# Rescheduling of the attention loop: logit lookahead, output-projection fillers, the split of the first output weight unit, and the release of the convolution operands

A Trainium2 kernel in raw Bass, reviewed for correctness before it was run.

## The reference

~~~python
import jax, jax.numpy as jnp
from jax import lax
import numpy as np
D_MODEL = 1024
BATCH = 1
SEQ = 512
DEPTH = 1
DEC_BATCH = 8
DEC_SEQ = 16
PAST_LEN = 256
CHUNK = 64
D_MIX = D_MODEL
D_CONV = D_MIX // 2
CONV_W = 3
N_HEADS = 8
HEAD_DIM = (D_MIX - D_CONV) // N_HEADS
N_KV_HEADS = 2
GROUP = N_HEADS // N_KV_HEADS
ROT_DIM = HEAD_DIM // 4
ROPE_THETA = 500000.0
N_IDX_HEADS = 8
IDX_DIM = 64
IDX_ROT_DIM = IDX_DIM // 4
TOP_K = 256
Q_BLOCK = 128
D_FF = 2816
EPS = 1e-6
SPLITS = (D_CONV, D_CONV, D_CONV,
          N_HEADS * HEAD_DIM, N_KV_HEADS * HEAD_DIM, N_KV_HEADS * HEAD_DIM,
          N_IDX_HEADS * IDX_DIM, IDX_DIM, N_IDX_HEADS)
D_IN = sum(SPLITS)
SPLIT_POINTS = tuple(int(s) for s in np.cumsum(SPLITS)[:-1])
kernel_name = 'hybrid_conv_dsa_macaron_stream_step'
def rmsnorm(x, g):
    xf = x.astype(jnp.float32)
    y = xf * lax.rsqrt(jnp.mean(xf * xf, axis=-1, keepdims=True) + EPS)
    return (y * g.astype(jnp.float32)).astype(x.dtype)
def swiglu(x, w_gate, w_up, w_down):
    return (jax.nn.silu(x @ w_gate) * (x @ w_up)) @ w_down
def rope_partial(x, pos, rot):
    half = rot // 2
    inv = ROPE_THETA ** (-jnp.arange(half, dtype=jnp.float32) * (2.0 / rot))
    ang = pos.astype(jnp.float32)[:, None] * inv[None, :]
    cos = jnp.cos(ang)[None, :, None, :]
    sin = jnp.sin(ang)[None, :, None, :]
    xr = x[..., :rot].astype(jnp.float32)
    x1, x2 = xr[..., :half], xr[..., half:]
    xr = jnp.concatenate([x1 * cos - x2 * sin, x1 * sin + x2 * cos], axis=-1).astype(x.dtype)
    return jnp.concatenate([xr, x[..., rot:]], axis=-1)
def dsa_attention(q, q_idx, w_idx, k, v, k_idx, q_pos, n_sel):
    B, T = q.shape[0], q.shape[1]
    S = k.shape[1]
    qb = Q_BLOCK if T % Q_BLOCK == 0 else T
    nb = T // qb
    key_pos = jnp.arange(S)
    def blocks(a):
        return jnp.moveaxis(a.reshape((B, nb, qb) + a.shape[2:]), 1, 0)
    def one_block(args):
        qq, qi, wi, pp = args
        limit = (pp // CHUNK + 1) * CHUNK
        adm = key_pos[None, :] < limit[:, None]
        dots = jnp.einsum('bthd,bsd->bths', qi.astype(jnp.float32), k_idx.astype(jnp.float32)) * (IDX_DIM ** -0.5)
        score = jnp.einsum('bths,bth->bts', jax.nn.relu(dots), wi.astype(jnp.float32))
        score = jnp.where(adm[None], score, -jnp.inf)
        _, sel = lax.top_k(score, n_sel)
        valid = sel < limit[None, :, None]
        k_sel = jax.vmap(lambda kb, ib: kb[ib])(k, sel)
        v_sel = jax.vmap(lambda vb, ib: vb[ib])(v, sel)
        qg = qq.reshape(B, qb, N_KV_HEADS, GROUP, HEAD_DIM)
        logits = jnp.einsum('btkgd,btnkd->btkgn', qg, k_sel).astype(jnp.float32) * (HEAD_DIM ** -0.5)
        logits = jnp.where(valid[:, :, None, None, :], logits, -jnp.inf)
        p = jax.nn.softmax(logits, axis=-1).astype(v.dtype)
        o = jnp.einsum('btkgn,btnkd->btkgd', p, v_sel)
        return o.reshape(B, qb, N_HEADS * HEAD_DIM)
    out = lax.map(one_block, (blocks(q), blocks(q_idx), blocks(w_idx), q_pos.reshape(nb, qb)))
    return jnp.moveaxis(out, 0, 1).reshape(B, T, N_HEADS * HEAD_DIM)
def trunk_layer(x, pos, k_past, v_past, idxk_past, conv_prev,
                ffn1_norm, ffn1_w_gate, ffn1_w_up, ffn1_w_down,
                mix_norm, w_in, conv_w, q_norm, k_norm, idx_k_norm, w_out,
                ffn2_norm, ffn2_w_gate, ffn2_w_up, ffn2_w_down):
    B, T, _ = x.shape
    x = x + 0.5 * swiglu(rmsnorm(x, ffn1_norm), ffn1_w_gate, ffn1_w_up, ffn1_w_down)
    h = rmsnorm(x, mix_norm)
    z = h @ w_in
    gb, gc, xv, q, k, v, qi, ki, wi = jnp.split(z, SPLIT_POINTS, axis=-1)
    u = gc * xv
    up = jnp.concatenate([conv_prev.astype(u.dtype), u], axis=1)
    conv = sum(up[:, j:j + T] * conv_w[j] for j in range(CONV_W))
    conv_out = gb * conv
    conv_state = up[:, up.shape[1] - (CONV_W - 1):]
    q = rope_partial(rmsnorm(q.reshape(B, T, N_HEADS, HEAD_DIM), q_norm), pos, ROT_DIM)
    k = rope_partial(rmsnorm(k.reshape(B, T, N_KV_HEADS, HEAD_DIM), k_norm), pos, ROT_DIM)
    v = v.reshape(B, T, N_KV_HEADS, HEAD_DIM)
    qi = rope_partial(qi.reshape(B, T, N_IDX_HEADS, IDX_DIM), pos, IDX_ROT_DIM)
    ki = rope_partial(rmsnorm(ki, idx_k_norm)[:, :, None, :], pos, IDX_ROT_DIM)[:, :, 0]
    wi = wi * (N_IDX_HEADS ** -0.5)
    k_all = jnp.concatenate([k_past.astype(k.dtype), k], axis=1)
    v_all = jnp.concatenate([v_past.astype(v.dtype), v], axis=1)
    ki_all = jnp.concatenate([idxk_past.astype(ki.dtype), ki], axis=1)
    L = k_all.shape[1]
    n_sel = max(1, min(TOP_K, L // 4))
    attn = dsa_attention(q, qi, wi, k_all, v_all, ki_all, pos, n_sel)
    x = x + jnp.concatenate([conv_out, attn], axis=-1) @ w_out
    x = x + 0.5 * swiglu(rmsnorm(x, ffn2_norm), ffn2_w_gate, ffn2_w_up, ffn2_w_down)
    return x, k, v, ki, conv_state
def setup_inputs(seed: int = 0) -> dict:
    key = jax.random.key(seed)
    ks = jax.random.split(key, 24)
    f32 = jnp.float32
    nrm = lambda k, shape, s: jax.random.normal(k, shape, f32) * s
    gain = lambda k, n: 1.0 + nrm(k, (DEPTH, n), 0.02)
    return {
        'x_prompt': nrm(ks[0], (BATCH, SEQ, D_MODEL), 1.0),
        'x_sample': nrm(ks[1], (DEC_BATCH, DEC_SEQ, D_MODEL), 1.0),
        'cache_k': nrm(ks[2], (DEPTH, DEC_BATCH, PAST_LEN, N_KV_HEADS, HEAD_DIM), 1.0),
        'cache_v': nrm(ks[3], (DEPTH, DEC_BATCH, PAST_LEN, N_KV_HEADS, HEAD_DIM), 1.0),
        'cache_idx_k': nrm(ks[4], (DEPTH, DEC_BATCH, PAST_LEN, IDX_DIM), 1.0),
        'state_conv': nrm(ks[5], (DEPTH, DEC_BATCH, CONV_W - 1, D_CONV), 0.5),
        'ffn1_norm': gain(ks[6], D_MODEL),
        'ffn1_w_gate': nrm(ks[7], (DEPTH, D_MODEL, D_FF), D_MODEL ** -0.5),
        'ffn1_w_up': nrm(ks[8], (DEPTH, D_MODEL, D_FF), D_MODEL ** -0.5),
        'ffn1_w_down': nrm(ks[9], (DEPTH, D_FF, D_MODEL), D_FF ** -0.5),
        'mix_norm': gain(ks[10], D_MODEL),
        'w_in': nrm(ks[11], (DEPTH, D_MODEL, D_IN), D_MODEL ** -0.5),
        'conv_w': nrm(ks[12], (DEPTH, CONV_W, D_CONV), CONV_W ** -0.5),
        'q_norm': gain(ks[13], HEAD_DIM),
        'k_norm': gain(ks[14], HEAD_DIM),
        'idx_k_norm': gain(ks[15], IDX_DIM),
        'w_out': nrm(ks[16], (DEPTH, D_MIX, D_MODEL), D_MIX ** -0.5),
        'ffn2_norm': gain(ks[17], D_MODEL),
        'ffn2_w_gate': nrm(ks[18], (DEPTH, D_MODEL, D_FF), D_MODEL ** -0.5),
        'ffn2_w_up': nrm(ks[19], (DEPTH, D_MODEL, D_FF), D_MODEL ** -0.5),
        'ffn2_w_down': nrm(ks[20], (DEPTH, D_FF, D_MODEL), D_FF ** -0.5),
    }
def reference(x_prompt, x_sample, cache_k, cache_v, cache_idx_k, state_conv,
              ffn1_norm, ffn1_w_gate, ffn1_w_up, ffn1_w_down,
              mix_norm, w_in, conv_w, q_norm, k_norm, idx_k_norm, w_out,
              ffn2_norm, ffn2_w_gate, ffn2_w_up, ffn2_w_down):
    Bp, Tp = x_prompt.shape[0], x_prompt.shape[1]
    Bs, Ts = x_sample.shape[0], x_sample.shape[1]
    past = cache_k.shape[2]
    pos_p = jnp.arange(Tp)
    pos_s = past + jnp.arange(Ts)
    dt = x_prompt.dtype
    empty_kv = jnp.zeros((Bp, 0, N_KV_HEADS, HEAD_DIM), dt)
    empty_ik = jnp.zeros((Bp, 0, IDX_DIM), dt)
    zero_conv = jnp.zeros((Bp, CONV_W - 1, D_CONV), dt)
    hp, hs = x_prompt, x_sample
    kp_l, vp_l, ip_l, cp_l, ks_l, vs_l, is_l, cs_l = [], [], [], [], [], [], [], []
    for l in range(DEPTH):
        w = (ffn1_norm[l], ffn1_w_gate[l], ffn1_w_up[l], ffn1_w_down[l],
             mix_norm[l], w_in[l], conv_w[l], q_norm[l], k_norm[l], idx_k_norm[l], w_out[l],
             ffn2_norm[l], ffn2_w_gate[l], ffn2_w_up[l], ffn2_w_down[l])
        hp, kp, vp, ip, cp = trunk_layer(hp, pos_p, empty_kv, empty_kv, empty_ik, zero_conv, *w)
        hs, ks_, vs, is_, cs = trunk_layer(hs, pos_s, cache_k[l], cache_v[l], cache_idx_k[l], state_conv[l], *w)
        kp_l.append(kp); vp_l.append(vp); ip_l.append(ip); cp_l.append(cp)
        ks_l.append(ks_); vs_l.append(vs); is_l.append(is_); cs_l.append(cs)
    k_prompt = jnp.stack(kp_l); v_prompt = jnp.stack(vp_l)
    idx_k_prompt = jnp.stack(ip_l); conv_prompt = jnp.stack(cp_l)
    k_sample = jnp.stack(ks_l); v_sample = jnp.stack(vs_l)
    idx_k_sample = jnp.stack(is_l); conv_sample = jnp.stack(cs_l)
    return (hp, hs, k_prompt, v_prompt, idx_k_prompt, conv_prompt, k_sample, v_sample, idx_k_sample, conv_sample)
_drawn_inputs = setup_inputs
def setup_inputs(seed=0):
    import zlib
    import numpy as np
    out = dict(_drawn_inputs(seed))
    spreads = {}
    factors = {'ffn1_norm': 3.549,
     'q_norm': 25.371,
     'k_norm': 8.607,
     'idx_k_norm': 3.037,
     'ffn2_norm': 8.0}
    for name, (base, spread) in spreads.items():
        noise = np.random.default_rng([zlib.crc32(name.encode()), seed]).standard_normal(out[name].shape)
        drawn = base * np.exp(spread * noise) if base else spread * noise
        out[name] = __import__('jax').numpy.asarray(drawn.astype(out[name].dtype))
    for name, factor in factors.items():
        out[name] = (out[name] * factor).astype(out[name].dtype)
    return out
~~~

## The kernel before

This version passed the check below.

Parts that the change does not touch are left out, as marked.

~~~python
from contextlib import ExitStack
import numpy as np
import concourse.bass as bass
from concourse import mybir
F32 = mybir.dt.float32
F32R = mybir.dt.float32r
BF16 = mybir.dt.bfloat16
ALU = mybir.AluOpType
ACT = mybir.ActivationFunctionType
AX = mybir.AxisListType
P = 128
D = 1024
C = D // P
F = 2816
NF = F // P
SEQ, NB, NT, PAST = 512, 8, 16, 256
TOK = SEQ + NB * NT
TT = TOK // P
HALF = TOK // 2
HD = 64
NG = 4
ROT = 8
KP = 128
KD = 68
PAD = 4
EPS = 1e-6
SD = PAST + P
TAKEN = -3.4e38
NEVER = -3.0e38
OFF = -1.0e30
MASKED = 1.0e30
BIG = 3.0e38
GU = NF
PLAIN = 4
PAIRS = (NF - PLAIN) // 2
SETS = 2 * PAIRS
TAIL = 16
REST_ORDER = ((0, 1, 2), (2, 0, 1))
REST, DSETS = 6, 8
DN = REST + DSETS
ALL_SETS = SETS + DSETS
Q4 = 4 * P
UF = GU + DN
OPERAND_ORDER = (tuple(range(7)), (1, 3, 2, 0, 4, 5, 6), (0, 4, 1, 2, 3, 5, 6))
U_TOK, U_CONV, U_OUT, U_FFN2 = UF, UF + 6, UF + 12, UF + 16
TOK_N = (420, 420, 512)
NJ = TT * len(TOK_N)
TOK_BANKS = (0, 1, 2, 3, 4, 5, 0, 1, 2, 3, 7, 0, 1, 2, 3)
X_PARTS = ((0, 1), (1, 2), (2, 3), (3, 4), (4, 6), (6, 8))
W_CHUNKS = ((0, 1), (1, 2), (2, 4), (4, 6), (6, 8))
WARM_UP = 16
NPROJ, NOUT = 12, 8
def trunk(nc, xt, gu1, dn1, gu2, dn2, wtok, wconv, wout, small, gains, kcache, vcache, ikcache,
          conv_past, tables, bf_tables, x_keep, y_out, k_out, v_out, ik_out, conv_out):
    with ExitStack() as ctx:
        def sb(name, shape, dt=F32):
            return ctx.enter_context(nc.sbuf_tensor(name, shape, dt))
        def sem(name):
            return ctx.enter_context(nc.semaphore(name))
        ps = ctx.enter_context(nc.psum_tensor("ps", [P, 8, 512], F32))
        with ExitStack() as operands_scope:
            xr = operands_scope.enter_context(nc.sbuf_tensor("xr", [P, C, TOK], F32R))
        x = sb("x", [P, C, TOK])
        with ExitStack() as operands_scope:
            xh = operands_scope.enter_context(nc.sbuf_tensor("xh", [P, C, TOK], F32R))
            xl = operands_scope.enter_context(nc.sbuf_tensor("xl", [P, C, TOK], F32R))
            ht = operands_scope.enter_context(nc.sbuf_tensor("ht", [P, 6 * TOK], F32R))
# ... lines 68 to 96 left out
        with ExitStack() as ffn_scope:
            fs = lambda name, shape, dt=F32: ffn_scope.enter_context(nc.sbuf_tensor(name, shape, dt))
            with ExitStack() as sums_scope:
                xd = sums_scope.enter_context(nc.sbuf_tensor("xd", [P, 5, 2, 2 * TOK], F32))
            xs = fs("xs", [P, 5, 2, 2 * TOK], F32R)
            sums = fs("sums", [P, 2 * Q4])
            with ExitStack() as quart_scope:
                quart_r = quart_scope.enter_context(nc.sbuf_tensor("quart_r", [P, 4, HALF], F32R))
# ... lines 105 to 150 left out
        masks = {t: mask[:, a:a + width[t]] for t, a in mask_at.items()}
        x_in = [sem(f"x_in{i}") for i in range(len(X_PARTS))]
        consts_in = sem("consts_in")
        ones_set = sem("ones_set")
        small_in = sem("small_in")
        raw_in = [sem("raw_in0"), sem("raw_in1")]
        part_in = [sem(f"part_in{i}") for i in range(len(W_CHUNKS) + 1)]
        part_hi = sem("part_hi")
        quarter_lo = sem("quarter_lo")
# ... lines 160 to 185 left out
        var_ready = sem("var_ready")
        rstd_ready = sem("rstd_ready")
        diag_ready = sem("diag_ready")
        bcast_done = sem("bcast_done")
        rbc_ready = sem("rbc_ready")
        glu_g_ready = sem("glu_g_ready")
        glu_free = sem("glu_free")
        tanh_ready = sem("tanh_ready")
        glu_m_ready = sem("glu_m_ready")
        hid_ready = sem("hid_ready")
        hh_ready = sem("hh_ready")
        hl_ready = sem("hl_ready")
        rest_added = sem("rest_added")
        snap_added = sem("snap_added")
        set_added = sem("set_added")
        tok_job = sem("tok_job")
        tok_evac = sem("tok_evac")
        proj_job = sem("proj_job")
        proj_evac = sem("proj_evac")
        bank_full = {b: sem(f"bank{b}_full") for b in range(4, 8)}
        bank_free = {b: sem(f"bank{b}_free") for b in range(4, 8)}
        ikc_in = sem("ikc_in")
        kc_in = sem("kc_in")
        vc_in = sem("vc_in")
        dchain = sem("vector_chain")
        pchain = sem("gpsimd_chain")
        ki_ss_ready = sem("ki_ss_ready")
        k_ss_ready = sem("k_ss_ready")
        q_ss_ready = sem("q_ss_ready")
        head_rs_ready = sem("head_rs_ready")
        q_squared = sem("q_squared")
        ki_ready = sem("ki_ready")
        qi_ready = sem("qi_ready")
        k_ready = sem("k_ready")
        q_ready = sem("q_ready")
        wfold_ready = sem("wfold_ready")
        relu_used = sem("relu_used")
# ... lines 223 to 244 left out
        WITHOUT_PART = (12, 20, 28, 36)
        DOT_TILES = (3, 2)
        ATT_TILES = (3, 4, 2, 1, 0)
        ITEMS = [(t, n) for t in ATT_TILES for n in range(8)]
# ... lines 249 to 251 left out
        for n, (t, h) in enumerate([(t, h) for t in DOT_TILES for h in range(8)]):
            place(("dot", t, h), 4 + n % 2)
        for b in range(NB):
            place(("dot", 4, b), 4 + b % 3)
        place("decsum", 7)
        for h in range(8):
            place(("dot", 1, h), 4 + h % 2)
        for n, job in enumerate(["tk0", "tk1", "tq0", "tq1", "tq2", "tq3", "tq4"]):
            place(job, 4 + n % 2)
        for n, item in enumerate(ITEMS):
            place(("logit", n), 4 + n % 2)
            if n == turned_with(n):
                place(("turn", n), 6)
            if item[1] == 7:
                place(("pv", item[0]), 7)
        def parts_by(n):
            if n < 8:
                return 4 * (n + 1)
            return 32 + n - 8 - sum(m <= n for m in WITHOUT_PART)
        def jobs_by(n):
            parts = parts_by(n)
            return 8 + parts // 8 if parts <= 32 else 12 + (parts - 32) // 4
        def item_of(job):
            return next(n for n in range(len(ITEMS)) if jobs_by(n) > job)
        PROJ_SPLITS = {0: U_CONV + 5, item_of(9): U_OUT}
        QUARTERS = {14 + q: (U_OUT + 1, q) for q in range(4)}
        QUARTERS |= {item_of(15) + 1 + n: (U_OUT + 2, q) for q, n in enumerate((0, 1, 2, 6))}
        CONV_QUARTERS = (0, 1, 3, 5)
        GPSIMD_FROM = 12
        def issued_by(n):
            return min(n + 3 if n < 15 else 19 if n == 15 else n + 5, len(ITEMS))
        TOK_OUTS = (2, 4, 6, 7)
        ROUNDS = {4: {0: 1, 1: 2, 2: 2, 3: 1, 4: 2, 5: 1},
                  2: {5: 1, 6: 2, 7: 1, 10: 1, 11: 1, 12: 1, 13: 1},
                  1: {n: 1 for n in (0, 1, 3, 5, 6, 7, 8, 9, 12, 13, 14, 15, 16, 17, 18, 19)}}
        CONV_SPLITS = {8: (0,), 9: (1,), 10: (2,), 11: (3,)}
        def x_part(c):
            return next(i for i, (a, b) in enumerate(X_PARTS) if a <= c < b)
        def load_x(eng, i):
            a, b = X_PARTS[i]
            eng.dma_start(x[:, a:b, :], xt[:, a:b, :]).then_inc(x_in[i], 16)
        def quarter(buf, U, q):
            return buf[:, U % 2, 512 * q:512 * (q + 1)]
        def w_part(c):
            return next(i for i, (a, b) in enumerate(W_CHUNKS) if a <= c < b)
        def chunk_cols(flat, i):
            a, b = W_CHUNKS[i]
            return flat.rearrange("p (m n) -> p m n", m=2)[:, :, P * a:P * b]
        def quarters_before(U):
            return 3 * (0 if U == U_CONV else U - U_OUT)
        def first_part(buf, i):
            return chunk_cols(buf[:, 0, :], i)
        def load_part(eng, src, i):
            eng.dma_start(first_part(raw, i), chunk_cols(src, i)).then_inc(part_in[i], 16)
        def wait_bank_free(eng, job):
            b, k = bank_use[job]
            if k:
                eng.wait_ge(bank_free[b], k)
        def wait_bank_full(eng, job):
            b, k = bank_use[job]
            eng.wait_ge(bank_full[b], k + 1)
        def wait_bank_read(eng, job):
            b, k = bank_use[job]
            eng.wait_ge(bank_free[b], k + 1)
        def bank(job):
            return bank_use[job][0]
        def wait_unit_used(eng, U):
            if U < U_TOK:
                eng.wait_ge(unit_done, U + 1)
            elif U < U_CONV:
                eng.wait_ge(tok_job, 5 * (U - U_TOK) + 5)
            elif U < U_OUT:
                eng.wait_ge(proj_job, 2 * (U - U_CONV) + 2)
            else:
                eng.wait_ge(proj_job, NPROJ + 4 * (U - U_OUT) + 4)
        def turned_bank(t):
            if t == 4:
# ... lines 329 to 337 left out
        def turned(n):
            t, m = ITEMS[n]
            if t == 1:
                return zq[:, (0, 3)[m // 4] + m // 2 % 2, :]
# ... lines 342 to 344 left out
        def turned_pair(n, r, k):
            t, m = ITEMS[n]
            if t == 1:
                return wt_pair[m // 4][:, :, 256 * r + P * k:256 * r + P * (k + 1)]
# ... lines 349 to 351 left out
        def nth_of_kind(n):
            return sum((t == 4) == (ITEMS[n][0] == 4) for t, m in ITEMS[:n])
        def attended(buf, t):
            if t == 4:
                return buf[:, 4:8, SEQ:TOK].rearrange("p g (b t) -> p b g t", b=NB)
            return buf[:, 4:8, t * P:(t + 1) * P]
        def operand(i, part, phase=0):
            if 1 <= i <= 3 or phase != 1 and i < 5:
                return xs[:, i, part, :].rearrange("p (c t) -> p c t", c=4)
            if phase == 0:
# ... lines 362 to 383 left out
        X_SOURCE = (quadrant(0, 0), quadrant(1, 0),
# ... lines 385 to 387 left out
        H_SOURCE = (None,
# ... lines 389 to 393 left out
        RING = (0, 1, 2, 3, 4, 6, 5)
        W_PARTS = ((0, 2), (2, 4), (6, 7), (4, 6))
# ... lines 396 to 410 left out
        def unit_n(U):
            return 4 * TOK_N[(U - U_TOK) // 2] if U < U_CONV else 2048
        block = ctx.enter_context(nc.Block())
        @block.sync
        def _(sp):
# ... lines 416 to 419 left out
            def ffn(k, gu, dn, kept):
# ... lines 421 to 436 left out
                else:
                    for s in range(2):
                        load(base + s, s, gu[s], 2048)
                    for c in range(C):
                        sp.wait_ge(proj_evac, NPROJ + NOUT + c + 1)
                        sp.dma_start(kept[:, c, :], x[:, c, :]).then_inc(x_kept, 16)
                with sp.Fori(1, PLAIN // 2 + 1) as i:
# ... lines 444 to 465 left out
            ffn(0, gu1, dn1, xt)
            for n, U in enumerate(range(U_TOK, U_CONV)):
                load(U, U % 2, wtok[n, :, 0:unit_n(U)], unit_n(U))
            for n, U in enumerate(range(U_CONV, U_OUT)):
                load(U, U % 2, wconv[n], 2048)
            for n, U in enumerate(range(U_OUT, U_FFN2)):
                load(U, U % 2, wout[n], 2048)
            sp.wait_ge(k_ready, 1)
# ... lines 474 to 490 left out
        def _(pe):
# ... lines 492 to 551 left out
            def product(slot, i, fresh, acc, last=True, phase=0):
                out, ah, al = ps[:, 4 * slot + acc, 0:HALF], wh_flat, wl_flat
                bh, bl, at = operand(i, 0, phase), operand(i, 1, phase), Q4 * RING[i]
                for c in range(4):
                    w = slice(at + P * c, at + P * (c + 1))
                    mm = partial(out, ah[:, w], al[:, w], bh[:, c, :], bl[:, c, :], fresh and c == 0, last and c == 3)
                return mm
            def set_unit(k, p, slot, first=False):
                g = ALL_SETS * k + 2 * p + slot
                U = U_FFN2 * k + PLAIN + 2 * p + slot
# ... lines 562 to 631 left out
            def rest_unit(slot, n, first, last, bank_waits):
# ... lines 633 to 635 left out
                for f, j in order:
                    if first and f == 0:
                        pe.wait_ge(*bank_waits[j])
                    mm = token_halves((2 * j, 2 * j + 1), weight(wh, slot, 4 * f + j),
                                      weight(wl, slot, 4 * f + j),
                                      rest_operand(n, 0)[:, f * TOK:(f + 1) * TOK],
                                      rest_operand(n, 1)[:, f * TOK:(f + 1) * TOK],
                                      first and f == 0, last and f == 1)
                    if last and f == 1 and j < 3:
                        mm.then_inc(down_done, 1)
                mm.then_inc(unit_done, 1)
            def ffn(k):
# ... lines 648 to 650 left out
                else:
                    pe.wait_ge(lo_ready, base + 1)
                    for part, (cs, m) in enumerate((cs, m) for cs in (range(0, 4), range(4, 8)) for m in range(2)):
                        if cs[0] == 0:
                            pe.wait_ge(proj_evac, NPROJ + 2 * NOUT - 1 + m)
                        for c in cs:
                            if m == 0:
                                pe.wait_ge(xh_ready, C * stage + c + 1)
                                pe.wait_ge(xl_ready, C * stage + c + 1)
                            if part == 3 and c == 6:
                                broadcast_rstd(stage)
                            mm = glu_part(0, m, c)
                            if part == 2 and c == 5:
                                column_sums(stage)
                    mm.then_inc(unit_done, 1)
                pe.wait_ge(*((lo_ready, base + 2) if k else (part_lo, 5)))
                for c in range(C):
                    if k == 0 and c == 3:
                        column_sums(stage)
                    if k == 0 and c == 6:
                        broadcast_rstd(stage)
                    glu_part(1, 0, c)
# ... lines 673 to 701 left out
            def tok_part(g, half, t, i):
                U, J = U_TOK + 2 * g + half, TT * g + t
# ... lines 704 to 712 left out
            def tok_unit(g, half, tiles=range(TT)):
                pe.wait_ge(lo_ready, U_TOK + 2 * g + half + 1)
                for t in tiles:
                    bank_, J = TOK_BANKS[TT * g + t], TT * g + t
                    if half == 0 and bank_ in TOK_BANKS[:J]:
                        pe.wait_ge(tok_evac, J - TOK_BANKS[:J][::-1].index(bank_))
                    tok_half(g, half, t)
# ... lines 720 to 737 left out
                    pe.matmul(ps[r:r + HD, bank(job), 0:PAST], q, ikct[r:r + HD, b, :], start=True, stop=True)
                    mm = pe.matmul(ps[r:r + HD, bank(job), PAST:SD], q, kit[r:r + HD, SEQ:TOK],
                                   start=True, stop=True)
                mm.then_inc(bank_full[bank(job)], 1)
            def sum_heads(b):
                wait_bank_read(pe, ("dot", 4, b))
                if b == 0:
                    pe.wait_ge(tok_evac, NJ)
                mm = pe.matmul(ps[:, bank("decsum"), 0:SD], spread[:, 112 - NT * b:240 - NT * b],
                               rp[:, b % 2, 0:SD], start=(b == 0), stop=(b == NB - 1))
                mm.then_inc(dec_relu_used, 1)
                if b == NB - 1:
                    pe.matmul(ps[:, bank("decsum"), SD:SD + 1], ident, ones[:, 0:1], start=True, stop=True)\
                        .then_inc(bank_full[bank("decsum")], 1)
            def proj_part(b, c):
                U = U_CONV + b // 2 if b < NPROJ else U_OUT + (b - NPROJ) // 4
                if c == 0:
                    pe.wait_ge(lo_ready, U + 1)
                    if U in (U_CONV, U_OUT + 1, U_OUT + 2):
                        pe.wait_ge(quarter_lo, quarters_before(U) + 3)
                    if b < 2:
                        pe.wait_ge(tok_evac, NJ - TOK_BANKS[::-1].index(2 * b + 1))
                    else:
                        pe.wait_ge(proj_evac, b - 1)
                banks = (2 * (b % 2), 2 * (b % 2) + 1)
                if b < NPROJ:
                    i, chunk, last = 8 * (b % 2) + c, c, c == C - 1
                else:
                    i, chunk, last = 4 * c + (b - NPROJ) % 4, 4 * ((b - NPROJ) // NOUT) + c, c == 3
                mm = token_halves(banks, weight(wh, U % 2, i), weight(wl, U % 2, i), xh[:, chunk, :],
                                  xl[:, chunk, :], c == 0, last)
                if last:
                    mm.then_inc(proj_job, 1)
            def proj(b):
                for c in range(C if b < NPROJ else 4):
                    proj_part(b, c)
            def logits_sample(n):
                t, m = ITEMS[n]
                job = ("logit", n)
                pe.wait_ge(mask_ready, ATT_TILES.index(t) + 1)
                wait_bank_free(pe, job)
                pe.matmul(ps[:, bank(job), 0:width[t]], bft[:, m, :], masks[t], start=True, stop=False)
                for r in (0, HD):
                    q = q_all[r:r + HD, 4 * SEQ + m * HD:4 * SEQ + (m + 1) * HD]
                    pe.matmul(ps[r:r + HD, bank(job), 0:PAST], q, kct[r:r + HD, m, :],
                              start=False, stop=False)
                    mm = pe.matmul(ps[r:r + HD, bank(job), PAST:SD], q, kt[r:r + HD, SEQ:TOK],
                                   start=False, stop=True)
                mm.then_inc(bank_full[bank(job)], 1)
            def logits_pair(n):
                t, m = ITEMS[n]
                for k in (n, n + 1):
                    wait_bank_free(pe, ("logit", k))
                for k in (n, n + 1):
                    r = HD * (k % 2)
                    pe.matmul(ps[:, bank(("logit", k)), 0:width[t]], qt[r:r + HD, m // 2, t * P:(t + 1) * P],
                              kt[r:r + HD, 0:width[t]], start=True, stop=True)\
                        .then_inc(bank_full[bank(("logit", k))], 1)
            def logits(n):
                if n >= len(ITEMS):
                    return
                if ITEMS[n][0] == 4:
                    logits_sample(n)
                elif n % 2 == 0:
                    logits_pair(n)
            def turn_weights(n):
                pe.wait_ge(p_sample_ready if ITEMS[n][0] == 4 else p_ready, nth_of_kind(n) + 1)
                first = n if n < 24 else n - 1 if n < 32 else n - 3
                turn_token_tile(("turn", n), [weights(i)[:, k * P:(k + 1) * P] for i in range(first, n + 1)
                                              for k in range(width[ITEMS[n][0]] // P)])
            def weigh_sample_values(n):
                t, m = ITEMS[n]
                if m == 0:
                    wait_bank_free(pe, ("pv", t))
# ... lines 812 to 819 left out
            def weigh_four_heads(n):
                t, m = ITEMS[n]
                if m == 3:
                    wait_bank_free(pe, ("pv", t))
# ... lines 824 to 880 left out
            for b in range(NB):
                if b in (2, 4, 6):
                    for ahead in range(b + 1, min(b + 3, NB)):
                        dots_sample(ahead)
                proj_part(1, b)
# ... lines 886 to 902 left out
            for job in ("tk0", "tk1", "tq3", "tq4"):
                wait_bank_read(pe, job)
            pe.wait_ge(kc_in, 16)
            pe.wait_ge(vc_in, 16)
            proj(6)
            pe.wait_ge(mask0_ready, 1)
            logits(0)
            proj(7)
            def filler(i):
                if 32 <= i < 36:
                    pe.wait_ge(cvl_ready, i - 31)
                if i < 32:
                    proj_part(8 + i // 8, i % 8)
                else:
                    proj_part(12 + (i - 32) // 4, i % 4)
            for n in range(len(ITEMS)):
                if n == turned_with(n):
                    turn_weights(n)
                for ahead in range(issued_by(n - 1), issued_by(n)):
                    logits(ahead)
                for i in range(parts_by(n - 1), parts_by(n)):
                    filler(i)
                if ITEMS[n][0] == 4:
                    weigh_sample_values(n)
                elif n % 4 == 3:
                    weigh_four_heads(n)
            for i in range(parts_by(len(ITEMS) - 1), 64):
                filler(i)
            wait_bank_read(pe, ("pv", ATT_TILES[-1]))
            for b in range(NPROJ + NOUT, NPROJ + 2 * NOUT):
                proj(b)
            ffn(1)
        @block.scalar
        def _(act):
            def copy(out, in_, scale=1.0):
                return nc.scalar.activation(out, in_, ACT.Copy, scale=scale)
            def split_hi(U, k, slot, n):
                act.wait_ge(raw_in[slot], 16 * (k + slot))
                copy(wh[:, slot, 0:n], raw[:, slot, 0:n]).then_inc(hi_ready, 1)
            def operand_hi(stage, c):
                copy(xh[:, c, :], x[:, c, :], scale=gain(stage, c)).then_inc(xh_ready, 1)
            def square(stage, c):
                if stage and c == 0:
                    act.wait_ge(bcast_done, stage)
                if c > 2:
# ... lines 948 to 961 left out
            def ffn(k):
# ... lines 963 to 968 left out
                for c in range(C):
                    if k == 0:
                        act.wait_ge(x_in[x_part(c)], 16)
                    else:
                        act.wait_ge(proj_evac, NPROJ + NOUT + c + 1)
                        if c >= 4:
                            act.wait_ge(proj_job, NPROJ + 2 * NOUT)
                    operand_hi(2 * k, c)
                    if k:
                        square(2 * k, c)
                    if k == 0 and c == W_CHUNKS[w_part(c)][0]:
                        first_weights(w_part(c))
                    if k == 0 and 3 <= c < 7:
                        square(0, c - 3)
                if k:
# ... lines 984 to 1010 left out
                def snapshot(p, slot, i):
                    g = ALL_SETS * k + 2 * p + slot
                    act.wait_ge(prod_done, 6 * g + (1, 3, 4)[i])
                    if not (isinstance(g, int) and g == 0):
                        act.wait_ge(out_ready, 3 * g - (2, 0, 1)[i])
                    copy(snap[:, i, :], ps[:, 4 * slot + (0, 0, 2)[i], 0:HALF]).then_inc(snap_ready, 1)
# ... lines 1017 to 1024 left out
                def period(p, slot, block, ahead=True, early=False, second=False):
                    g = ALL_SETS * k + 2 * p + slot
                    gate = slot == 0
                    np_, ns = (p, 1) if gate else (p + 1, 0)
                    if not early and not second:
                        snapshot(p, slot, 0)
                    if ahead:
# ... lines 1032 to 1077 left out
                def down_period(q):
# ... lines 1079 to 1103 left out
                    if q == 3:
                        hid_operand_hi(2, 3)
                    if k == 0 and q == 5:
                        act.wait_ge(xo_lo, operand_no(k, 2, 6))
                    if k == 0 and q > 4:
                        for c in (2 * q - 10, 2 * q - 9):
                            wait_chunk(act, 0, c)
# ... lines 1111 to 1188 left out
            def turned_out(job, dst, n, scale=1.0):
                wait_bank_full(act, job)
                src = ps[:, bank(job), 0:n * P]
                if len(dst.shape) == 3:
                    src = src.rearrange("p (j t) -> p j t", j=n)
                elif len(dst.shape) == 4:
                    src = src.rearrange("p (j b t) -> p j b t", j=n, b=NB)
                copy(dst, src, scale=scale).then_inc(bank_free[bank(job)], 1)
# ... lines 1197 to 1203 left out
            def exp_out(n):
                t, m = ITEMS[n]
                job = ("logit", n)
                out = weights(n)[:, 0:width[t]]
# ... lines 1208 to 1218 left out
            def normalise(n):
                act.wait_ge(inverse_ready, n + 1)
                out = weights(n)[:, 0:width[ITEMS[n][0]]]
                copy(out, out, scale=stat[:, 80 + n:81 + n]).then_inc(p_ready, 1)
            def weights_out(n):
                t, m = ITEMS[n]
                job = ("turn", n)
                wait_bank_full(act, job)
                if n >= 12 and t == 4:
                    act.wait_ge(pv_done, n - 3)
                elif n >= 4:
# ... lines 1230 to 1267 left out
            for t in DOT_TILES:
                for h in range(8):
                    relu_out(t, h, n)
                    if n % 2 and n // 2 in CONV_QUARTERS:
                        quarter_hi_of(U_CONV, CONV_QUARTERS.index(n // 2))
                    if n % 2 and n // 2 in TOK_OUTS:
                        tok_out(2, TOK_OUTS.index(n // 2))
                    n += 1
            tok_out(2, TT - 1)
            act.wait_ge(tok_evac, NJ)
            nc.scalar.activation(q_all[:, :], zq_flat, ACT.Square).then_inc(q_squared, 1)
            mixer_hi(U_CONV + 1)
            mixer_hi(U_CONV + 2)
            for h in range(8):
                relu_out(1, h, n)
                n += 1
            act.wait_ge(relu_used, 24)
            act.dma_start(kct, kcache).then_inc(kc_in, 16)
            act.dma_start(vc, vcache).then_inc(vc_in, 16)
            mixer_hi(U_CONV + 3)
            turned_out("tk0", kt[:, 0:SEQ], 4)
            turned_out("tk1", kt[:, SEQ:TOK], 1)
            for t in range(TT):
                turned_out(f"tq{t}", qt[:, :, t * P:(t + 1) * P] if t < 4 else qt_s, 4, scale=qgain[:, 0:1])
            mixer_hi(U_CONV + 4)
            exp_out(0)
            normalise(0)
            exp_out(1)
            for n in range(len(ITEMS)):
                if n == 8 * (n // 8) in (8, 16):
                    attended_hi(n // 8 - 1)
                if n in CONV_SPLITS:
                    act.wait_ge(proj_job, NPROJ)
                    for i in CONV_SPLITS[n]:
                        conv_hi(i)
                if n == turned_with(n):
                    weights_out(n)
                if n + 1 < 8:
                    normalise(n + 1)
                if n in PROJ_SPLITS:
                    mixer_hi(PROJ_SPLITS[n])
                if n in (25, 33):
                    attended_hi(n // 8 - 1)
                if n in QUARTERS and ITEMS[n][0] != 4:
                    quarter_hi_of(*QUARTERS[n])
                for ahead in range(issued_by(n - 1), issued_by(n)):
                    exp_out(ahead)
                if n in QUARTERS and ITEMS[n][0] == 4:
                    quarter_hi_of(*QUARTERS[n])
            attended_hi(len(ATT_TILES) - 1)
            mixer_hi(U_OUT + 3)
            mixer_hi(U_FFN2)
            act.wait_ge(kv_stored, 64)
            ffn(1)
        @block.vector
        def _(dve):
# ... lines 1324 to 1370 left out
            def ffn(k):
# ... lines 1372 to 1437 left out
                def set_sums(p, slot):
# ... lines 1439 to 1441 left out
                    dve.wait_ge(raw_in[slot], 16 * (h + slot))
                    if not (isinstance(g, int) and g == 0):
                        dve.wait_ge(set_lo, 3 * g - 1)
                    dve.tensor_tensor(s1, a[2], a[3], ALU.add).then_inc(sum_ready, 1)
# ... lines 1446 to 1480 left out
                def period(p, slot, block, ahead=True, early=False, second=False):
                    np_, ns = (p, 1) if slot == 0 else (p + 1, 0)
                    if ahead and not early:
                        set_sums(np_, ns)
                    out_of(p, slot, 0, block)
# ... lines 1486 to 1501 left out
                    if ahead:
                        set_rest(np_, ns, 1)
                    if not early and not second:
                        out_of(p, slot, 1, block)
                    if not early:
# ... lines 1507 to 1573 left out
                def down_period(q):
# ... lines 1575 to 1583 left out
                    if q == 0:
                        hid_operand_lo(2, 0)
                    if ahead and q not in (4, 5):
                        down_set_lo(q + 1, 0)
                        down_last_sum(q + 1)
# ... lines 1589 to 1618 left out
                    add_bank(q, 2)
                    if k == 0 and q in (5, 6):
                        for c in (2 * q - 10, 2 * q - 9):
                            operand_lo(1, c)
# ... lines 1623 to 1781 left out
            def proj_out(b):
                dve.wait_ge(proj_job, b + 1)
                src = both(2 * (b % 2))
                if b >= NPROJ:
                    c = (b - NPROJ) % NOUT
                    dve.scalar_tensor_tensor(out=halves(x[:, c, :]), in0=src, scalar=1.0,
                                             in1=halves(x[:, c, :]), op0=ALU.mult, op1=ALU.add)\
# ... lines 1789 to 1805 left out
            def conv_lo(i):
                dve.wait_ge(cvh_ready, i + 1)
                dve.tensor_tensor(xl[:, i, :], conv_o[:, i, :], xh[:, i, :].bitcast(F32), ALU.subtract)\
                    .then_inc(cvl_ready, 1)
            def masked_min(n):
                t, m = ITEMS[n]
                job = ("logit", n)
                low, negated = stat[:, n:n + 1], ps[:, bank(job), 0:width[t]]
                wait_bank_full(dve, job)
                if t == 4:
                    dve.tensor_reduce(low, negated, AX.X, ALU.min).then_inc(max_ready, 1)
                    return
                if t:
# ... lines 1819 to 1821 left out
                dve.tensor_tensor_reduce(weights(n)[:, 0:width[t]], negated, masks[t], 1.0, BIG,
                                         ALU.add, ALU.min, low).then_inc(bank_free[bank(job)], 1)
            def inverse_total(n):
                dve.wait_ge(exp_ready, nth_of_kind(n) + 1)
                dve.reciprocal(stat[:, 80 + n:81 + n], stat[:, 40 + n:41 + n]).then_inc(inverse_ready, 1)
            def normalise(n):
                t, m = ITEMS[n]
                job = ("logit", n)
                wait_bank_read(dve, job)
# ... lines 1831 to 1873 left out
            for n, (t, h) in enumerate((t, h) for t in DOT_TILES for h in range(8)):
                add_head(t, h)
                if n % 2 and n // 2 in CONV_QUARTERS:
                    quarter_lo_of(U_CONV, CONV_QUARTERS.index(n // 2))
            dve.wait_ge(relu_used, 16)
            close_scores(3)
# ... lines 1880 to 1892 left out
            for b in range(NB):
# ... lines 1894 to 1900 left out
                elif b == TT + 1:
                    mean_of_squares(8, 3 * TT, q_ss_ready)
                    mixer_lo(U_CONV + 1)
            wait_bank_full(dve, "decsum")
            dve.wait_ge(score_fill, 1)
# ... lines 1906 to 1913 left out
            close_scores(1)
            mixer_lo(U_CONV + 2)
            head_scale(k4, 2, TT, gn[:, 1, :], 2)
            rotate(k4, 2, k_ready)
# ... lines 1918 to 1921 left out
            rotate(heads8, 8, q_ready)
            mixer_lo(U_CONV + 3)
            top_rounds(3, 3)
            proj_out(4)
            top_rounds(3, 4)
            mask_of(3)
            proj_out(5)
            mixer_lo(U_CONV + 4)
            top_rounds(2, 3)
            proj_out(6)
            masked_min(0)
            masked_min(1)
            inverse_total(0)
            top_rounds(2, 5)
            inverse_total(1)
            proj_out(7)
            for n in range(len(ITEMS)):
                if n == 16 or n == 8:
                    attended_lo(n // 8 - 1)
                for i in CONV_SPLITS.get(n, ()):
                    conv_lo(i)
                if 8 <= n + 1 < GPSIMD_FROM:
                    normalise(n + 1)
                for ahead in range(issued_by(n - 1), issued_by(n)):
                    masked_min(ahead)
                for t, rounds in ROUNDS.items():
                    top_rounds(t, rounds.get(n, 0))
                    if n == max(rounds):
                        mask_of(t)
                if n + 2 < 8:
                    inverse_total(n + 2)
                for b in range(jobs_by(n - 1), jobs_by(n)):
                    proj_out(b)
                if n in PROJ_SPLITS:
                    mixer_lo(PROJ_SPLITS[n])
                if n in QUARTERS:
                    quarter_lo_of(*QUARTERS[n])
                if n in (25, 33):
                    attended_lo(n // 8 - 1)
            for b in range(jobs_by(len(ITEMS) - 1), NPROJ + 2 * NOUT):
                if b == NPROJ + NOUT - 1:
                    attended_lo(len(ATT_TILES) - 1)
                proj_out(b)
                if b == NPROJ + NOUT:
                    mixer_lo(U_OUT + 3)
                if b == NPROJ + NOUT + 3:
                    mixer_lo(U_FFN2)
                if b >= NPROJ + NOUT + 4:
                    operand_lo(2, b - (NPROJ + NOUT + 4))
                    if b > NPROJ + NOUT + 4:
                        add_squares(2, b - (NPROJ + NOUT + 4))
            ffn(1)
        @block.gpsimd
        def _(pool):
            chained = [0]
            def link(ins):
                chained[0] += 1
                ins.then_inc(pchain, 1)
# ... lines 1980 to 2025 left out
            def normalise(n):
                t, m = ITEMS[n]
                if t == 4:
                    wait_bank_read(pool, ("logit", n))
# ... lines 2030 to 2033 left out
                pool.tensor_scalar(p, p, inverse, 1.0, ALU.mult, ALU.mult)\
                    .then_inc(p_sample_ready if t == 4 else p_ready, 1)
            for n in range(GPSIMD_FROM, len(ITEMS)):
                normalise(n)
            norm_factors(2)
# ... lines 2039 to 2061 left out
def lay_out(i):
# ... lines 2063 to 2090 left out
    return {
# ... lines 2092 to 2099 left out
        "small": np.concatenate([norms, conv_w, np.tile(gains[0], 2)[:, None], q_columns()], axis=1),
# ... lines 2101 to 2107 left out
OUTS = {"y_out": (P, C, TOK), "k_out": (P, TT, P), "v_out": (P, TT, P), "ik_out": (P, TT, HD),
        "conv_out": (P, 4, NB + 1, 2)}
def build(nc, arrays):
    args = {n: nc.dram_tensor(n, v.shape, mybir.dt.from_np(v.dtype), kind="ExternalInput").ap()
            for n, v in arrays.items()}
    args |= {n: nc.dram_tensor(n, s, F32, kind="ExternalOutput").ap() for n, s in OUTS.items()}
    args["x_keep"] = nc.dram_tensor("x_keep", (P, C, TOK), F32, kind="Internal").ap()
# ... lines 2115 to 2132 left out
~~~

## The change

The change smooths the mixer's attention loop so that TensorE's projection fillers start one item earlier and the logits run less far ahead. The first output unit `U_OUT` is split into high and low parts a quarter at a time over items 4 to 7, instead of in one piece. A new semaphore `chunks_used` lets the convolution operands overwrite chunks 0 to 3 of `xh` as soon as the last projection has read them. From item 15 on, the logits and their masked minima are issued after the fillers and the vector work of the same item.

~~~diff
--- before.py
+++ after.py
@@ -200,8 +200,9 @@
         set_added = sem("set_added")
         tok_job = sem("tok_job")
         tok_evac = sem("tok_evac")
         proj_job = sem("proj_job")
+        chunks_used = sem("chunks_used")
         proj_evac = sem("proj_evac")
         bank_full = {b: sem(f"bank{b}_full") for b in range(4, 8)}
         bank_free = {b: sem(f"bank{b}_free") for b in range(4, 8)}
         ikc_in = sem("ikc_in")
@@ -266,26 +267,27 @@
                 place(("pv", item[0]), 7)
         def parts_by(n):
             if n < 8:
                 return 4 * (n + 1)
-            return 32 + n - 8 - sum(m <= n for m in WITHOUT_PART)
+            return 32 + n - 7 - sum(m <= n for m in WITHOUT_PART)
         def jobs_by(n):
             parts = parts_by(n)
             return 8 + parts // 8 if parts <= 32 else 12 + (parts - 32) // 4
         def item_of(job):
             return next(n for n in range(len(ITEMS)) if jobs_by(n) > job)
-        PROJ_SPLITS = {0: U_CONV + 5, item_of(9): U_OUT}
-        QUARTERS = {14 + q: (U_OUT + 1, q) for q in range(4)}
+        PROJ_SPLITS = {0: U_CONV + 5}
+        QUARTERS = {4 + q: (U_OUT, q) for q in range(4)}
+        QUARTERS |= {14 + q: (U_OUT + 1, q) for q in range(4)}
         QUARTERS |= {item_of(15) + 1 + n: (U_OUT + 2, q) for q, n in enumerate((0, 1, 2, 6))}
         CONV_QUARTERS = (0, 1, 3, 5)
         GPSIMD_FROM = 12
         def issued_by(n):
-            return min(n + 3 if n < 15 else 19 if n == 15 else n + 5, len(ITEMS))
+            return min(n + 3 if n < 15 else n + 4, len(ITEMS))
         TOK_OUTS = (2, 4, 6, 7)
         ROUNDS = {4: {0: 1, 1: 2, 2: 2, 3: 1, 4: 2, 5: 1},
                   2: {5: 1, 6: 2, 7: 1, 10: 1, 11: 1, 12: 1, 13: 1},
                   1: {n: 1 for n in (0, 1, 3, 5, 6, 7, 8, 9, 12, 13, 14, 15, 16, 17, 18, 19)}}
-        CONV_SPLITS = {8: (0,), 9: (1,), 10: (2,), 11: (3,)}
+        CONV_SPLITS = {7: (0,), 8: (1,), 9: (2,), 10: (3,)}
         def x_part(c):
             return next(i for i, (a, b) in enumerate(X_PARTS) if a <= c < b)
         def load_x(eng, i):
             a, b = X_PARTS[i]
@@ -297,9 +299,9 @@
         def chunk_cols(flat, i):
             a, b = W_CHUNKS[i]
             return flat.rearrange("p (m n) -> p m n", m=2)[:, :, P * a:P * b]
         def quarters_before(U):
-            return 3 * (0 if U == U_CONV else U - U_OUT)
+            return 3 * (0 if U == U_CONV else 1 + U - U_OUT)
         def first_part(buf, i):
             return chunk_cols(buf[:, 0, :], i)
         def load_part(eng, src, i):
             eng.dma_start(first_part(raw, i), chunk_cols(src, i)).then_inc(part_in[i], 16)
@@ -752,9 +754,9 @@
             def proj_part(b, c):
                 U = U_CONV + b // 2 if b < NPROJ else U_OUT + (b - NPROJ) // 4
                 if c == 0:
                     pe.wait_ge(lo_ready, U + 1)
-                    if U in (U_CONV, U_OUT + 1, U_OUT + 2):
+                    if U in (U_CONV, U_OUT, U_OUT + 1, U_OUT + 2):
                         pe.wait_ge(quarter_lo, quarters_before(U) + 3)
                     if b < 2:
                         pe.wait_ge(tok_evac, NJ - TOK_BANKS[::-1].index(2 * b + 1))
                     else:
@@ -767,8 +769,10 @@
                 mm = token_halves(banks, weight(wh, U % 2, i), weight(wl, U % 2, i), xh[:, chunk, :],
                                   xl[:, chunk, :], c == 0, last)
                 if last:
                     mm.then_inc(proj_job, 1)
+                if b == NPROJ - 1 and c == 3:
+                    mm.then_inc(chunks_used, 1)
             def proj(b):
                 for c in range(C if b < NPROJ else 4):
                     proj_part(b, c)
             def logits_sample(n):
@@ -917,12 +921,16 @@
                     proj_part(12 + (i - 32) // 4, i % 4)
             for n in range(len(ITEMS)):
                 if n == turned_with(n):
                     turn_weights(n)
-                for ahead in range(issued_by(n - 1), issued_by(n)):
-                    logits(ahead)
+                if n < 15:
+                    for ahead in range(issued_by(n - 1), issued_by(n)):
+                        logits(ahead)
                 for i in range(parts_by(n - 1), parts_by(n)):
                     filler(i)
+                if n >= 15:
+                    for ahead in range(issued_by(n - 1), issued_by(n)):
+                        logits(ahead)
                 if ITEMS[n][0] == 4:
                     weigh_sample_values(n)
                 elif n % 4 == 3:
                     weigh_four_heads(n)
@@ -1296,9 +1304,9 @@
             for n in range(len(ITEMS)):
                 if n == 8 * (n // 8) in (8, 16):
                     attended_hi(n // 8 - 1)
                 if n in CONV_SPLITS:
-                    act.wait_ge(proj_job, NPROJ)
+                    act.wait_ge(chunks_used, 1)
                     for i in CONV_SPLITS[n]:
                         conv_hi(i)
                 if n == turned_with(n):
                     weights_out(n)
@@ -1941,10 +1949,11 @@
                 for i in CONV_SPLITS.get(n, ()):
                     conv_lo(i)
                 if 8 <= n + 1 < GPSIMD_FROM:
                     normalise(n + 1)
-                for ahead in range(issued_by(n - 1), issued_by(n)):
-                    masked_min(ahead)
+                if n < 15:
+                    for ahead in range(issued_by(n - 1), issued_by(n)):
+                        masked_min(ahead)
                 for t, rounds in ROUNDS.items():
                     top_rounds(t, rounds.get(n, 0))
                     if n == max(rounds):
                         mask_of(t)
@@ -1957,8 +1966,11 @@
                 if n in QUARTERS:
                     quarter_lo_of(*QUARTERS[n])
                 if n in (25, 33):
                     attended_lo(n // 8 - 1)
+                if n >= 15:
+                    for ahead in range(issued_by(n - 1), issued_by(n)):
+                        masked_min(ahead)
             for b in range(jobs_by(len(ITEMS) - 1), NPROJ + 2 * NOUT):
                 if b == NPROJ + NOUT - 1:
                     attended_lo(len(ATT_TILES) - 1)
                 proj_out(b)
~~~

## The check

The check is the build for the chip, then a run in the instruction-level simulator with its race detector on. The run must end, and the outputs must be finite and agree with the reference within bounds. The ways it can end:

A. it passes
B. a data race: two accesses to the same memory (SBUF, PSUM or DRAM) that nothing orders, a PSUM bank conflict among them
C. a semaphore race: a wait that different increments can meet, or an increment or clear that is not ordered with a wait and can change what the wait sees
D. deadlock or hang: instructions wait on each other for ever, whether the build finds the cycle, the simulator stops, or the run times out
E. NaN or inf turns up in an output or on the way
F. wrong values: finite, but they differ from the reference by more than the check allows
G. a read of memory that was never written or still holds another tile's data, or an access out of bounds
H. the build refuses the kernel: no space, an operand or instruction that the hardware rules do not allow, or a check of the builder such as low-precision accumulation
I. the chip stops the program with an error

## The review, before the run

The riskiest part is order between engines. Each engine has its own instruction stream and meets the others only through semaphores (the Trainium skill, "Trainium Architecture — The Big Picture"). A move on one engine must therefore fit the unchanged order on the others. The diff moves work in the TensorE and VectorE loops. In the ScalarE loop it changes only the wait before `conv_hi`.

**Convolution operands: safe as far as shown.**
- `chunks_used` rises at b = 11, c = 3, which is filler part 27. `parts_by(5)` = 24 and `parts_by(6)` = 28, so that part runs at item 6, before `conv_hi(0)` at item 7.
- Matmuls complete in order, so all reads of `xh[:, 0:4]` by projections 0 to 11 are over by then. Parts 28 to 31 read chunks 4 to 7 only.
- `conv_lo` follows `cvh_ready`. Fillers 32 to 35 now fall at items 8 to 11 and need `cvl_ready` 1 to 4, which items 7 to 10 supply.
- The bodies that fill `conv_o` are not shown. Chunk 0 should be finished well before item 7.

**Quarter counts: safe.** `quarters_before` gives 0, 3, 6 and 9 for `U_CONV`, `U_OUT`, `U_OUT+1` and `U_OUT+2`. TensorE's list of units was extended to match. Slot 0 is free once `proj_job` reaches 10, which is part 15 at item 3, and the first `U_OUT` quarter comes at item 4.

**Job counts: safe.** `jobs_by(7)` = 12, `jobs_by(11)` = 13 and `jobs_by(16)` = 14. Each `proj_out` follows fillers of the same or an earlier item. `item_of(15)` is now 25, so the `U_OUT+2` quarters land at items 26, 27, 28 and 32.

**Lookahead at item 15: this does not close.**
- `issued_by(14)` = 17 and `issued_by(15)` = 19, so item 15 issues aheads 17 and 18.
- `QUARTERS[15]` is `(U_OUT + 1, 1)`, and `ITEMS[15][0]` is 4, because items 8 to 15 belong to tile 4.

*ScalarE at item 15.* The early branch asks `ITEMS[n][0] != 4`, so it is skipped. `exp_out(17)` and `exp_out(18)` run first. Only then does `if n in QUARTERS and ITEMS[n][0] == 4:` run `quarter_hi_of(U_OUT+1, 1)`.

*VectorE at item 15.* `quarter_lo_of(*QUARTERS[n])` now comes first. `masked_min(17)` and `masked_min(18)` come afterwards, under the new `if n >= 15:`.

The two orders form a cycle:
1. `quarter_lo_of(U_OUT+1, 1)` must wait for the high part of that quarter, since a low part is the raw value minus the high part. ScalarE makes that high part.
2. ScalarE reaches it only after `exp_out(17)`.
3. `exp_out(17)` takes `weights(17)` and `stat[:, 17:18]`, which `masked_min(17)` writes, so it must wait for VectorE.
4. VectorE reaches `masked_min(17)` only after `quarter_lo_of`.

No earlier trip issues item 17, since item 14 issues only 16. TensorE cannot break the cycle. Its pair (18, 19) waits for the bank of logit 17, which `masked_min(17)` frees. GpSimd's `normalise(17)` waits for the missing exponentials.

The old VectorE loop ran `masked_min(17)` and `masked_min(18)` before `quarter_lo_of`, matching ScalarE's tile-4 order. Item 14 keeps that order because 14 < 15. At items 16 and 17 the tile is 2, so ScalarE splits the quarter before `exp_out`, and VectorE's new order fits. Only item 15 sits on both boundaries.

The bodies of `quarter_lo_of` and `exp_out` are not shown, but if either lacked its wait, it would read data not yet produced. That leaves a small chance of a race instead. The kinds of operation and the dtypes are unchanged, so numerics and legality carry little risk.

The place that deserves the least trust is VectorE's item 15, with `quarter_lo_of` ahead of `masked_min(17)` against ScalarE's opposite order.

A 4%, B 2%, C 1%, D 91%, E 0.5%, F 0.5%, G 0.5%, H 0.5%, I 0%.

Forecast: D.

## The result

The version deadlocked.

~~~text
DeadlockException: Deadlock detected!
simulate(): machine quiescent with 56 timeline(s) still parked — deadlock:
  core 0 I-10350: parked on SemWait { wait: SyncWait { sync_type: semaphore, id: 198, ant_name: Some("exp_ready"), wait_mode: sem_ge_imm, wait_value: Some(10), wait_reg: None }, receive_overhead_ns: 35 }
  core 0 I-10352: parked on DeviceAcquire { device: Engine { engine: Pool, component: WAIT_STAGE }, role: OTHER, parts: DeviceParts { mask: 65535, mode: 0 } }
  core 0 I-10354: parked on DeviceAcquire { device: Engine { engine: Pool, component: WAIT_STAGE }, role: OTHER, parts: DeviceParts { mask: 65535, mode: 0 } }
  core 0 I-10356: parked on DeviceAcquire { device: Engine { engine: Pool, component: WAIT_STAGE }, role: OTHER, parts: DeviceParts { mask: 65535, mode: 0 } }
  core 0 I-10358: parked on DeviceAcquire { device: Engine { engine: Pool, component: WAIT_STAGE }, role: OTHER, parts: DeviceParts { mask: 65535, mode: 0 } }
  core 0 I-10360: parked on DeviceAcquire { device: Engine { engine: Pool, component: WAIT_STAGE }, role: OTHER, parts: DeviceParts { mask: 65535, mode: 0 } }
  core 0 I-10362: parked on DeviceAcquire { device: Engine { engine: Pool, component: WAIT_STAGE }, role: OTHER, parts: DeviceParts { mask: 65535, mode: 0 } }
  core 0 I-10364: parked on DeviceAcquire { device: Engine { engine: Pool, component: WAIT_STAGE }, role: OTHER, parts: DeviceParts { mask: 65535, mode: 0 } }
  core 0 I-10366: parked on DeviceAcquire { device: Engine { engine: Pool, component: WAIT_STAGE }, role: OTHER, parts: DeviceParts { mask: 65535, mode: 0 } }
  core 0 I-10374: parked on DeviceAcquire { device: Engine { engine: Pool, component: ISSUE_QUEUE }, role: OTHER, parts: DeviceParts { mask: 65535, mode: 0 } }
  core 0 I-187: parked on SemWait { wait: SyncWait { sync_type: semaphore, id: 122, ant_name: Some("lo_ready"), wait_mode: sem_ge_imm, wait_value: Some(50), wait_reg: None }, receive_overhead_ns: 0 }
  core 0 I-3736: parked on DeviceAcquire { device: Engine { engine: PE, component: WAIT_STAGE }, role: OTHER, parts: DeviceParts { mask: 65535, mode: 0 } }
  core 0 I-3736: parked on SemWait { wait: SyncWait { sync_type: semaphore, id: 171, ant_name: Some("bank5_free"), wait_mode: sem_ge_imm, wait_value: Some(30), wait_reg: None }, receive_overhead_ns: 29 }
  core 0 I-3737: parked on DeviceAcquire { device: Engine { engine: PE, component: WAIT_STAGE }, role: OTHER, parts: DeviceParts { mask: 65535, mode: 0 } }
  core 0 I-3739: parked on DeviceAcquire { device: Engine 
~~~

## The repair

A later version passed the same check. Against the failing version:

~~~diff
--- before.py
+++ after.py
@@ -1310,23 +1310,23 @@
                         conv_hi(i)
                 if n == turned_with(n):
                     weights_out(n)
                 if n + 1 < 8:
                     normalise(n + 1)
                 if n in PROJ_SPLITS:
                     mixer_hi(PROJ_SPLITS[n])
                 if n in (25, 33):
                     attended_hi(n // 8 - 1)
-                if n in QUARTERS and ITEMS[n][0] != 4:
+                if n in QUARTERS and (ITEMS[n][0] != 4 or n == 15):
                     quarter_hi_of(*QUARTERS[n])
                 for ahead in range(issued_by(n - 1), issued_by(n)):
                     exp_out(ahead)
-                if n in QUARTERS and ITEMS[n][0] == 4:
+                if n in QUARTERS and ITEMS[n][0] == 4 and n != 15:
                     quarter_hi_of(*QUARTERS[n])
             attended_hi(len(ATT_TILES) - 1)
             mixer_hi(U_OUT + 3)
             mixer_hi(U_FFN2)
             act.wait_ge(kv_stored, 64)
             ffn(1)
         @block.vector
         def _(dve):
             chained = [0]
~~~

## Which parts matter

Each of these was run through the same check:

- only the part of the repair at lines 1319 to 1319 (from `if n in QUARTERS and ITEMS[n][0] != 4:`) of the failing version: failed with a data race ("RaceCondition: Single-core race (core 0) / READ(wh) without proper synchronization with prior op WRITE(wh) which is Activation instruction #445, but this READ is only synchronized with Activation instructions through #443. / Prior Instruction I-7073 : ACT Activation out=[dt.float32r@wh_set+3072:[[4096, 128], [1, 512]]] in=[dt.float32@raw_set+3072:[[4096, 128], [1, 512]], 0, 1, 0] func=ActivationFunctionType.Copy  update:S[quarter_hi]++1")
- only the part of the repair at lines 1323 to 1323 (from `if n in QUARTERS and ITEMS[n][0] == 4:`) of the failing version: deadlocked, as before

## Why

**The fault.** Two engines run the same two jobs of item 15 in opposite orders, and in each job one engine waits for the other.

`issued_by(14)` is 17 and `issued_by(15)` is 19, so item 15 issues aheads 17 and 18. `QUARTERS[15]` is `(U_OUT + 1, 1)`. Items 8 to 15 belong to tile 4, so `ITEMS[15][0]` is 4.

In code order at item 15:
- ScalarE skips `if n in QUARTERS and ITEMS[n][0] != 4:`, then runs `exp_out(17)` and `exp_out(18)`. Only after them does it run `quarter_hi_of(U_OUT+1, 1)`.
- VectorE runs `quarter_lo_of(*QUARTERS[n])` first. Only after it, under the new `if n >= 15:`, come `masked_min(17)` and `masked_min(18)`.

VectorE waits in the low split for the high split of that quarter. ScalarE holds that high split behind `exp_out(17)`, which needs the minimum of item 17. VectorE holds that minimum behind the low split.

Before the change, VectorE ran `masked_min` ahead of the quarter, as ScalarE does for tile 4. Item 14 still does so, because 14 < 15. Items 16 and 17 belong to tile 2, where ScalarE splits before `exp_out`. Only item 15 has both ScalarE's tile-4 order and VectorE's new order.

**The message.**
- A GpSimd instruction waits for `exp_ready` at 10. By `nth_of_kind(n) + 1`, as in `inverse_total`, that is item 17: items 0 to 7 and 16 give nine.
- `lo_ready` at 50 is `U + 1` for U = 49. `U_OUT` is 48, so this is `U_OUT+1`, the unit whose quarter is stuck.
- A TensorE instruction waits for `bank5_free` at 30. At item 15 TensorE issues the pair (18, 19), and logit 19 needs the bank 5 that `masked_min(17)` frees. The printed `place` calls give 27 for logit 19. The other three would have to come from lines left out, which is not confirmed.

**The repair.** Two conditions in the ScalarE loop move item 15's `quarter_hi_of` ahead of `exp_out(17)`. VectorE's low split can then finish, `masked_min(17)` follows, and `exp_out(17)` is fed. This cures the cycle. TensorE's and VectorE's new orders are left alone.

Both conditions are needed:
- With line 1319 alone, the quarter is split twice at item 15, before and after the exponentials. The run gets past item 15's cycle and then reports a race. The unordered write is at offset 3072, which is slot 1 (2048) plus 1024, so quarter 2. `U_OUT+1` is the only quartered unit in slot 1, so this is item 16's quarter. The extra `quarter_hi` increment can meet quarter 2's wait too early.
- With line 1323 alone, item 15's split is removed altogether. ScalarE still meets `exp_out(17)` while VectorE waits in the low split, and the run deadlocked as before.

**Not settled.** The bodies of `exp_out` and `quarter_lo_of` are left out, and the printed message, which is cut off, names no ScalarE or VectorE instruction. Their waits are inferred from the data they need, from the part runs, and from the `quarter_hi` update in the race message. Restoring VectorE's old order for item 15 alone should also break the cycle; not run.

## On a chip

The cycle would hang the chip as well, because ScalarE and VectorE would each stand at a wait that only the other's later work can meet. This rests on the code and on the Trainium skill, "Debugging Trainium Hangs", which names an unsatisfiable set of semaphore waits as one cause of a kernel hang; no chip run is shown.

## The review in hindsight

The review was right in letter and cause. The deciding step was to set the two engines' orders at item 15 side by side: "`QUARTERS[15]` is `(U_OUT + 1, 1)`, and `ITEMS[15][0]` is 4". It then checked items 14, 16 and 17 and found that they fit, which left item 15 alone. The repair treats exactly that item. The review also foresaw that GpSimd would wait in `normalise(17)` and TensorE at the pair (18, 19). The `exp_ready` wait at 10 fits the first, and a wait on `bank5_free` fits the second, though its value of 30 needs three placements that are not printed.

One sentence is too narrow: "In the ScalarE loop it changes only the wait before `conv_hi`." The loop text changes only there, but the new `PROJ_SPLITS`, `QUARTERS`, `CONV_SPLITS` and `issued_by` also move ScalarE work to other items. The review went on to use those tables correctly, so the slip did no harm.

## What to carry to other kernels

When a step is moved within one engine's loop, write out the order of that trip on every engine that shares its semaphores, and look for two jobs that appear in opposite orders with a wait each way. Do this first at trips where conditions of different kinds meet, here `n >= 15` on one engine and the tile number on another. When a job moves from one branch to another, change both conditions: in the part runs, running it twice ended in a data race, which a surplus increment that meets a later wait would explain, and dropping it left the hang.
